# A change to a kernel

A Trainium2 kernel in Tile. Each change is traced through the code before it is run; then its result is given, and at the end why.

## The inputs

From the reference program:

~~~python
D_MODEL = 1024
BATCH = 1
SEQ = 1024
DEPTH = 1
D_MIX = D_MODEL
M_HEADS = 4
M_DH = 96
M_W = M_HEADS * M_DH
M_CHUNK = 64
M_CONV = 4
A_HEADS = 6
A_KV = 2
A_DH = 64
A_W = A_HEADS * A_DH
A_KVW = A_KV * A_DH
WINDOW = 128
S_HEADS = 4
S_DH = 64
S_W = S_HEADS * S_DH
S_BLOCK = 128
EPS = 1e-6
SPLITS = (M_W, M_W, M_HEADS, M_HEADS, M_W,
          A_W, A_KVW, A_KVW, A_W,
          S_W, S_W, S_W, S_W)
N_IN = int(sum(SPLITS))
OFFSETS = tuple(int(o) for o in np.cumsum(SPLITS)[:-1])
DEPTH_2 = 2
N_EVEN = (DEPTH_2 + 1) // 2
N_ODD = DEPTH_2 // 2
NSA_HEADS = 8
HEAD_DIM = 64
KV_GROUPS = 2
HEADS_PER_GROUP = NSA_HEADS // KV_GROUPS
N_BRANCH = 3
CMP_BLOCK = 32
CMP_STRIDE = 16
CMP_HIDDEN = 128
SEL_BLOCK = 64
SEL_TOPK = 8
WINDOW_2 = 512
Q_BLOCK = 128
FORCE_BONUS = 1e4
NEG = -1e30
POOL_WIDTH = D_MODEL // 2
POOL_WINDOWS = (2, 4, 8, 16)
POOL_GROUPS = len(POOL_WINDOWS)
POOL_GROUP_DIM = POOL_WIDTH // POOL_GROUPS
NSA_WIDTH = NSA_HEADS * HEAD_DIM
CONV_WIDTH = 31
def setup_inputs(seed=0):
    out = dict(first_inputs(seed))
    for name, value in second_inputs(seed + 1).items():
        if name != "x":
            out[name + "_2"] = value
    return out
def setup_inputs(seed=0):
    import zlib
    import numpy as np
    out = dict(_drawn_inputs(seed))
    spreads = {}
    factors = {'g_post': 2.948,
     'm_conv_b': 6.396,
     'm_b_i': 64.0,
     'm_norm_g': 4.623,
     'm_skip': 7.615,
     'a_sinks': 43.937,
     'cmp_pos_k_2': 29.645,
     'conv_b_pw1_2': 6.078,
     'conv_b_dw_2': 3.332,
     'conv_ln_b_2': 6.388,
     'conv_b_pw2_2': 3.951,
     'cmp_pos_v_2': 3.131}
    for name, (base, spread) in spreads.items():
        noise = np.random.default_rng([zlib.crc32(name.encode()), seed]).standard_normal(out[name].shape)
        drawn = base * np.exp(spread * noise) if base else spread * noise
        out[name] = __import__('jax').numpy.asarray(drawn.astype(out[name].dtype))
    for name, factor in factors.items():
        out[name] = (out[name] * factor).astype(out[name].dtype)
    return out
~~~

## The kernel

This version passes the check below. Parts that the changes do not touch are left out, as marked.

~~~python
from contextlib import ExitStack
import concourse.bass as bass
import concourse.tile as tile
from concourse import mybir
from concourse._compat import with_exitstack
F32 = mybir.dt.float32
F32R = mybir.dt.float32r
AF = mybir.ActivationFunctionType
ALU = mybir.AluOpType
AX = mybir.AxisListType
PSUM = bass.MemoryType.PSUM
DRAM = bass.MemoryType.DRAM
P = 128
S = 1024
D = 1024
NT = S // P
KT = D // P
HS = S // 2
HT = HS // P
EPS = 1e-6
BIG = 1e33
M_H, M_D = 4, 96
A_H = 6
# ... lines 24 to 33 left out
SL_N = [2.0 ** (-8.0 * h / N_H) for h in range(1, N_H + 1)]
POOL_TAPS = 9
AHEAD, LATE = 2, 1
ORDER = (0, 1, 2, 3, 5, 6, 7, 4)
PM = 3
# ... lines 39 to 44 stand in the diff
        self.ctx = ctx
    def pool(self, ctx, name, bufs=1, side=None, **kw):
        if side:
            with self.tc.using_default_side(side):
                return ctx.enter_context(self.tc.tile_pool(name=name, bufs=bufs, reuse_waits="tile", **kw))
        return ctx.enter_context(self.tc.tile_pool(name=name, bufs=bufs, reuse_waits="tile", **kw))
    def setup(self):
        nc, I = self.nc, self.I
        ctx = self.ctx
        self.dr = ctx.enter_context(self.tc.tile_pool(name="dr", bufs=1, space=DRAM))
        cn = self.cn = self.pool(ctx, "cn")
# ... lines 56 to 60 left out
        ident = self.ident = cn.tile([P, P], F32, name="ident")
        nc.gpsimd.memset(ident, 1.0)
        nc.gpsimd.affine_select(ident, ident, pattern=[[-1, P]], compare_op=ALU.is_equal, fill=0.0,
                                base=0, channel_multiplier=1)
        ones = self.ones = cn.tile([P, P], F32, name="ones")
# ... lines 66 to 68 left out
    def psa(self, name="pa"):
        return self.psA.tile([P, 512], F32, name=name, tag="a")
    def pst(self):
        return self.psT.tile([P, 512], F32, name="pT", tag="t")
    def split(self, hi, lo, src):
        self.last_split = (self.nc.scalar.activation(hi, src, AF.Copy).ins,
                           self.nc.vector.tensor_tensor(lo, src, hi.bitcast(F32), op=ALU.subtract).ins)
    def mm3(self, ps, a, b, first, last):
        mm = self.nc.tensor.matmul
        mm(ps, a[0], b[0], start=first, stop=False)
        mm(ps, a[0], b[1], start=False, stop=False)
        mm(ps, a[1], b[0], start=False, stop=last)
    def kview(self, w, c0, c1):
        return w.rearrange("(k p) c -> p k c", p=P)[:, :, c0:c1]
    def rstd(self, ss, n, eps_tile, scale):
        nc = self.nc
        r = self.small.tile([P, n], F32, name="rstd", tag=f"rstd{n}", bufs=4)
        nc.scalar.activation(r, ss, AF.Sqrt, scale=scale, bias=eps_tile)
        nc.vector.reciprocal(r, r)
        return r
    def row_rstd(self, x, pool):
        nc = self.nc
        junk = pool.tile([P, D], F32, name="junk", tag="junk", bufs=1)
        ss = self.small.tile([P, 1], F32, name="ss", tag="ss", bufs=4)
        nc.scalar.activation(junk, x, AF.Square, accum_out=ss)
        return self.rstd(ss, 1, self.eps, 1.0 / D)
    def to_t(self, X, src, i, kts, k0=0):
        nc = self.nc
        for g in range(0, kts, 4):
# ... lines 98 to 177 stand in the diff
            pool = self.pool(st, "gate", 1, side="right")
            wv = I["w_mod"][0].rearrange("(k p) c -> k p c", p=P)
            acc = pool.tile([P, D], F32, name="gacc")
            for k in range(KT):
                w = pool.tile([P, D], F32, name="wg", tag="wg", bufs=3)
                nc.sync.dma_start(w, wv[k][:, 2 * D:])
                c = self.cT[:, k:k + 1]
                if k == 0:
                    nc.gpsimd.tensor_scalar(acc, w, c, 1.0, op0=ALU.mult, op1=ALU.mult)
# ... lines 187 to 199 left out
    def block1(self):
        nc, I = self.nc, self.I
        win = I["w_in"][0]
        self.stP = ExitStack()
        self.psP = self.pool(self.stP, "psP", 2, space=PSUM)
        self.rst = ExitStack()
        self.xs = [self.pool(self.rst, f"xs{j}") for j in range(2)]
# ... lines 207 to 215 stand in the diff
        aq = yp.tile([P, 3, S], F32, name="aq")
# ... lines 217 to 233 stand in the diff
        def proj_h(W, ev, hf):
            ps = self.psP.tile([P, 512], F32, name="pt", tag="p")
            self.half_t(X[hf], W, slice(0, P), ps)
            with self.tc.high_priority(offset=PRIO):
                ev(ps, hf, slice(hf * HS, hf * HS + HS))
        def proj(segs, ev):
            W = load(segs)
            for hf in range(2):
                proj_h(W, ev, hf)
        def cols(c):
            return [self.kview(win, c, c + P)]
# ... lines 245 to 248 left out
                v = self.wr.tile([P, HS], F32, name="vst", tag="vst", bufs=2)
# ... lines 250 to 260 left out
        def to_mv(t3):
            def put(pv, ii):
                o = 0
                while o < P:
                    h, r = divmod(t3 * P + o, M_D)
                    n = min(M_D - r, P - o)
# ... lines 267 to 276 stand in the diff
                c = lambda j: mpar[:, j * 3 + t3:j * 3 + t3 + 1]
                nc.vector.tensor_scalar(cu[:, t3], mu[:, 0:S], c(0), c(4), op0=ALU.mult, op1=ALU.add)
# ... lines 279 to 291 stand in the diff
            nc.gpsimd.memset(mu[:, 0:3], 0.0)
            proj(cols(2 * P), put_mu(mu))
            conv(2, mu)
        sta = ExitStack()
        ap = self.pool(sta, "b1a", 1)
        KA = ap.tile([P, 2, S], F32R, name="KA")
        VA = ap.tile([P, NT, 2, P], F32R, name="VA")
        stm = ExitStack()
        mp = self.pool(stm, "b1m", 1)
# ... lines 301 to 304 left out
        for t3 in range(3):
# ... lines 306 to 325 left out
        self.psT = self.pool(pst, "psTs", 2, space=PSUM)
# ... lines 327 to 344 left out
        for t3 in range(3):
# ... lines 346 to 349 left out
        late = [(heads(1800 + 64 * r), zgate(aq[:, r])) for r in range(3)] + \
            [(cols(2952 + m * P), zgate(sq[:, m])) for m in range(2)]
        for n, x in zip(GATES, late):
            with self.tc.issue_after(avs[n]):
                proj(*x)
        self.wst.close()
        self.stP.close()
        self.open_ring(self.rst, 2240)
# ... lines 358 to 368 stand in the diff
        sto = ExitStack()
        op = self.pool(sto, "b1o", 1)
# ... lines 371 to 391 stand in the diff
                nc.sync.dma_start(xi, I["x"][0, i * P:(i + 1) * P, :])
                nc.vector.scalar_tensor_tensor(x[:, i], x[:, i], r, ggp, op0=ALU.mult, op1=ALU.mult)
                nc.gpsimd.tensor_tensor(x[:, i], x[:, i], xi, op=ALU.add)
                nc.sync.dma_start(self.x_d[i], x[:, i])
            NX.append(self.prep_half(x, hf, I["mix_norm_2"][0], op))
        sto.close()
        return NX
    def gate_weights(self, pool, win):
        nc = self.nc
        raw = pool.tile([P, KT, 8], F32, name="gwr", tag="gwr", bufs=1)
        nc.sync.dma_start(raw, self.kview(win, 768, 776))
        W = pool.tile([P, KT, 40], F32R, name="gw", tag="gw", bufs=1)
        for c in range(0, 32, 8):
# ... lines 405 to 416 stand in the diff
        nc.sync.dma_start(self.gt_d[:, hf * HS:hf * HS + HS], g)
    def mlstm(self, cu, mv, mpar, st):
        nc, I = self.nc, self.I
        mp = self.pool(st, "ml", 1)
        H, DD, L = M_H, M_D, P
        R = NT * H
        HC = 2
        GS = HC * P
        ident = self.ident
# ... lines 426 to 445 left out
        rows = mp.tile([P, H * GS], F32, name="mrows", tag="mq", bufs=2)
# ... lines 447 to 453 left out
        nc.scalar.activation(t1, t1, AF.Exp, scale=-1.0)
        nc.scalar.activation(t1, t1, AF.Ln, bias=1.0)
# ... lines 456 to 464 left out
        M = mp.tile([1, NT + 1, H], F32, name="M")
# ... lines 466 to 473 left out
        pc = psm("pc2")
# ... lines 475 to 483 left out
        wi, ws, em = zf, t1, lf
        nc.vector.tensor_tensor(a, b, mt, op=ALU.subtract)
        nc.scalar.activation(wi, a, AF.Exp, bias=mg[:, 0:1])
        nc.scalar.activation(ws, u, AF.Exp, bias=mg[:, 1:2])
        nc.scalar.activation(em, mt, AF.Exp, scale=-1.0)
# ... lines 489 to 491 left out
        cols = mp.tile([P, 4, NT, H], F32, name="cols")
# ... lines 493 to 529 left out
        Y = {}
        def chunk(c, E):
# ... lines 532 to 534 left out
            if cc == 0:
                Y[gr] = mp.tile([P, HC, H, W1], F32, name="my", tag="my")
# ... lines 537 to 565 left out
        def normal(gr):
            y = Y[gr]
            stat = lambda n: mp.tile([P, HC, H], F32, name=n, tag=n)
            rd, ss, f = stat("rd"), stat("mss"), stat("mf")
            nc.scalar.activation(rd, y[:, :, :, DD], AF.Abs)
            nc.vector.tensor_tensor(rd, rd, cols[:, 3, gr * HC:gr * HC + HC], op=ALU.max)
            nc.vector.reciprocal(rd, rd)
            yn = mp.tile([P, HC * H * DD], F32, name="yn", tag="yn").rearrange("p (c e) -> p c e", c=HC)
            ynv = yn.rearrange("p c (h d) -> p c h d", h=H)
            nc.scalar.activation(ynv, y[:, :, :, :DD], AF.Square)
            nc.vector.tensor_reduce(ss, ynv, axis=AX.X, op=ALU.add)
            nc.vector.tensor_tensor(f, rd, rd, op=ALU.mult)
            nc.vector.tensor_tensor(f, f, ss, op=ALU.mult)
            nc.scalar.activation(f, f, AF.Sqrt, scale=1.0 / DD, bias=self.eps)
            nc.vector.reciprocal(f, f)
            nc.vector.tensor_tensor(f, f, rd, op=ALU.mult)
            nc.vector.tensor_tensor(ynv, y[:, :, :, :DD], f[:, :, :, None].to_broadcast([P, HC, H, DD]), op=ALU.mult)
            t = slice(gr * GS, gr * GS + GS)
            for ct in range(3):
                pu = psm("pu")
                for cc in range(HC):
                    nc.tensor.transpose(pu[:, cc * P:cc * P + P], yn[:, cc, ct * P:ct * P + P], ident)
                nc.vector.scalar_tensor_tensor(cu[:, ct, t], pu[:, :GS], mpar[:, 15 + ct:16 + ct], cu[:, ct, t], op0=ALU.mult, op1=ALU.add)
# ... lines 589 to 593 left out
    def pipelined(self, units, ahead, late=1):
        pend, wait = [], []
        def steps(s, x):
            for t, o in s(x):
                wait.append((o, t()))
                if len(wait) > late:
                    o, y = wait.pop(0)
# ... lines 601 to 609 left out
    def swa(self, aq, KA, VA):
        nc, I = self.nc, self.I
        st = ExitStack()
        sp = self.pool(st, "swa", 1)
        W = 2 * P
# ... lines 615 to 619 left out
        ns = self.bcast_rows(sp, "nsink", I["a_sinks"], A_H)
        nc.vector.tensor_scalar(ns, ns, -1.0, None, op0=ALU.mult)
        Q = {}
        def a_unit(i, g):
# ... lines 624 to 630 left out
            for r in range(N):
# ... lines 632 to 637 left out
                nc.scalar.activation(L[:, r, :w], L[:, r, :w], AF.Exp, scale=-1.0, bias=nm[:, 0, r:r + 1],
                                     accum_out=sm[:, 0, r:r + 1])
# ... lines 640 to 663 left out
    def stick(self, sq, SK, SV, avs):
        nc = self.nc
        st = ExitStack()
# ... lines 667 to 720 left out
    def load_x(self, x):
        for i in range(NT):
            self.nc.sync.dma_start(x[:, i], self.x_d[i])
    def open_ring(self, st, slot, side="left", raws=3):
        self.slot = slot
        self.wq = self.pool(st, "wq", raws, side=side)
        self.ws = [self.pool(st, f"wr{j}", 1, side=side) for j in range(2)]
    def ring_parts(self):
        self.ws.append(self.ws.pop(0))
        p = self.ws[-1]
        return (p.tile([P, self.slot], F32R, name="whi", tag="whi"), p.tile([P, self.slot], F32R, name="wlo", tag="wlo"))
    def xhalf(self):
        self.xs.append(self.xs.pop(0))
        p = self.xs[-1]
        return (p.tile([P, KT, HS], F32R, name="xh", tag="xh"), p.tile([P, KT, HS], F32R, name="xl", tag="xl"))
    def ring_w(self, segs, kt, c):
        nc = self.nc
        hi, lo = self.ring_parts()
        kp = max(1, (self.slot // 2) // c)
        for k0 in range(0, kt, kp):
            kn = min(kp, kt - k0)
            raw = self.wq.tile([P, self.slot // 2], F32, name="wraw", tag="wraw")
            rv = raw[:, :kn * c].rearrange("p (k c) -> p k c", c=c)
            o = 0
            for s in segs:
                n = s.shape[2]
                nc.sync.dma_start(rv[:, :, o:o + n], s[:, k0:k0 + kn, :])
                o += n
            self.split(hi[:, k0 * c:(k0 + kn) * c], lo[:, k0 * c:(k0 + kn) * c], raw[:, :kn * c])
        return (hi[:, :kt * c].rearrange("p (k c) -> p k c", c=c), lo[:, :kt * c].rearrange("p (k c) -> p k c", c=c))
    def ring_p(self, pieces, c0, c):
        nc = self.nc
# ... lines 753 to 776 stand in the diff
        return t
    def prep_half(self, x, hf, src, pool):
        nc = self.nc
        gain = self.load_gain(pool, src)
        X = self.xhalf()
        for i in range(HT):
            xi = x[:, hf * HT + i]
            xr = pool.tile([P, D], F32, name="xr", tag="xr", bufs=2)
            ss = self.small.tile([P, 1], F32, name="ss", tag="ss", bufs=4)
            nc.scalar.activation(xr, xi, AF.Square, accum_out=ss)
            r = self.rstd(ss, 1, self.eps, 1.0 / D)
            nc.vector.scalar_tensor_tensor(xr, xi, r, gain, op0=ALU.mult, op1=ALU.mult)
            self.to_t(X, xr, i, KT)
        return X
    def add_x(self, x, hf):
        nc = self.nc
        def ev(p, i, c0):
            xv = x[:, hf * HT + i, c0:c0 + p.shape[1]]
# ... lines 795 to 801 stand in the diff
        mids = []
        for f in range(f0, f0 + fn):
            if f - f0 in hooks:
                hooks[f - f0]()
            W = self.ring_w([self.kview(wg, f * P, f * P + P), self.kview(wu, f * P, f * P + P)], KT, 256)
            mh = mp.tile([P, HS], F32R, name="mh", tag="mh", bufs=5)
# ... lines 808 to 814 stand in the diff
            nc.vector.tensor_tensor(sl, pu, sl, op=ALU.mult)
            self.split(mh, ml, sl)
        dv = wd[f0 * P:(f0 + fn) * P].rearrange("(k p) c -> p k c", p=P)
        add = self.add_x(x, hf)
        wcols = lambda n: self.ring_w([dv[:, :, n * 512:n * 512 + 512]], fn, 512)
        def down(W, n, i):
            ps = self.psa("pdn")
            t = slice(i * P, i * P + P)
            for k in range(fn):
                self.mm3(ps, (mids[k][0][:, t], mids[k][1][:, t]), (W[0][:, k], W[1][:, k]), k == 0, k == fn - 1)
            add(ps, i, n * 512)
        if done:
            Ws = [wcols(n) for n in range(2)]
            for i in range(HT):
                for n in range(2):
                    down(Ws[n], n, i)
                done(hf * HT + i)
        else:
            for n in range(2):
                W = wcols(n)
                for i in range(HT):
                    down(W, n, i)
    def conf_setup(self, cp, z):
        nc, I = self.nc, self.I
        self.wdw = cp.tile([P, KT, CONV], F32, name="wdw")
        self.par = cp.tile([P, 40], F32, name="cpar")
# ... lines 841 to 860 left out
    def conf_pw1(self, X, hf, z, mp):
        nc, par = self.nc, self.par
        w1 = self.I["conv_w_pw1_2"][0]
        nc.gpsimd.tensor_copy(z[:, :, :CONV - 1], self.halo)
        for m in range(KT):
            W = self.ring_w([self.kview(w1, m * P, m * P + P), self.kview(w1, D + m * P, D + m * P + P)], KT, 256)
            pa, pg = self.psa("pa1"), self.psa("pg1")
# ... lines 868 to 875 left out
    def conf_dw(self, z, tp, m):
        nc = self.nc
        tap = lambda j: self.wdw[:, m, j:j + 1]
        acc = self.psD.tile([P, HS], F32, name="pdw", tag="d")
# ... lines 880 to 899 left out
    def conf_center(self, z, S1, tp):
        nc = self.nc
        c = z[:, :, CONV - 1:]
        mu = self.psD.tile([P, HS], F32, name="pmu", tag="d")
        nc.tensor.matmul(mu, self.inv, S1, start=True, stop=True)
        S2 = tp.tile([P, HS], F32, name="S2", tag="S1", bufs=1)
        for m in range(KT):
            nc.vector.tensor_tensor(c[:, m], c[:, m], mu, op=ALU.subtract)
            if m == 0:
                nc.scalar.activation(S2, c[:, m], AF.Square)
            else:
                q = tp.tile([P, HS], F32, name="prd", tag="prd", bufs=2)
                nc.scalar.activation(q, c[:, m], AF.Square)
                nc.gpsimd.tensor_tensor(S2, S2, q, op=ALU.add)
        return S2
    def conf_act(self, z, S2):
        nc, par = self.nc, self.par
        c = z[:, :, CONV - 1:]
        vr = self.psD.tile([P, HS], F32, name="pvr", tag="d")
        for i in range(HT):
            nc.tensor.matmul(vr[:, i:i + 1], S2[:, i * P:i * P + P], self.inv[:, 0:1], start=True, stop=True)
        rs = self.rstd(vr[:, 0:HT], HT, self.e5, 1.0)
        rb = self.psD.tile([P, HS], F32, name="prb", tag="d")
        for i in range(HT):
            nc.tensor.matmul(rb[:, i * P:i * P + P], rs[:, i:i + 1].to_broadcast([P, P]), self.ident, start=True, stop=True)
        X = self.xhalf()
        for m in range(KT):
            nc.vector.tensor_tensor(c[:, m], c[:, m], rb, op=ALU.mult)
            nc.scalar.activation(c[:, m], c[:, m], AF.Silu, scale=par[:, 24 + m:25 + m], bias=par[:, 32 + m:33 + m])
            self.split(X[0][:, m], X[1][:, m], c[:, m])
        return X
    def tail(self, x, mixX, W):
        nc, I = self.nc, self.I
        st = ExitStack()
        cp = self.pool(st, "cfc", 1, side="right")
        z = cp.tile([P, KT, CONV - 1 + HS], F32, name="z")
# ... lines 936 to 942 stand in the diff
            for i in range(hf * HT, hf * HT + HT):
                nc.gpsimd.tensor_tensor(x[:, i], x[:, i], b, op=ALU.add)
# ... lines 945 to 954 stand in the diff
                F1 = self.prep_half(x, 1, fn(0), mp)
        C0 = self.prep_half(x, 0, I["mix_norm_2"][1], mp)
        self.ffn_chunk(x, F1, 1, 0, 0, mp)
        self.conf_pw1(C0, 0, z, mp)
        bias2(0)
        ln = {}
        def ln1():
            ln["S1"] = self.conf_sum(z, mp)
        def ln2():
            ln["S2"] = self.conf_center(z, ln["S1"], mp)
        def ln3():
            ln["X"] = self.conf_act(z, ln["S2"])
        for c in range(1, nch):
            self.ffn_chunk(x, F1, 1, 0, c, mp, {1: ln2, 2: ln3} if c == nch - 1 else {})
            if c == nch - 3:
                dw(0, KT)
# ... lines 971 to 988 stand in the diff
            if c == 0:
                for i in range(HT):
                    self.final(x, i, gain, mp)
        st.close()
    def final(self, x, i, gain, pool):
        nc = self.nc
        t = pool.tile([P, D], F32, name="xr", tag="xr", bufs=2)
        ss = self.small.tile([P, 1], F32, name="ss", tag="ss", bufs=4)
        nc.scalar.activation(t, x[:, i], AF.Square, accum_out=ss)
        r = self.rstd(ss, 1, self.eps, 1.0 / D)
        nc.vector.scalar_tensor_tensor(t, x[:, i], r, gain, op0=ALU.mult, op1=ALU.mult)
        nc.sync.dma_start(self.out[0, i * P:(i + 1) * P, :], t)
    def nsa(self, X):
        nc, I = self.nc, self.I
        win = I["nsa_w_in_2"][0]
        st = ExitStack()
# ... lines 1005 to 1012 left out
        def proj_t(W, cols, ev, halves=(0, 1)):
# ... lines 1014 to 1027 left out
        for hf in range(2):
# ... lines 1029 to 1051 left out
        W = self.ring_w([self.kview(win, 512, 768)], KT, 256)
# ... lines 1053 to 1062 left out
        W = self.ring_w(q_cols(2), KT, 256)
# ... lines 1064 to 1069 left out
        W = self.ring_w([self.kview(win, 896, 1024), self.kview(win, 1152, 1304)], KT, 280)
# ... lines 1071 to 1094 left out
        self.xs = [self.pool(self.str_, "xt0")]
# ... lines 1096 to 1098 left out
        def mixed(hf):
            t = slice(hf * HS, hf * HS + HS)
            X = self.xhalf()
            for m in range(4):
                self.split2(X[0][:, m], X[1][:, m], q[:, m, t])
                self.split2(X[0][:, 4 + m], X[1][:, 4 + m], u[:, m, t])
            return X
        mx = [mixed(0)]
        sta.close()
        self.stA = ExitStack()
        self.psA = self.pool(self.stA, "psA2", 4, space=PSUM)
        self.psD = self.pool(self.stA, "psD", 2, space=PSUM)
# ... lines 1111 to 1117 stand in the diff
        st.close()
        return mx, W
    def split2(self, hi, lo, src):
        self.nc.scalar.activation(hi, src, AF.Copy)
        self.nc.vector.tensor_tensor(lo, src, hi.bitcast(F32), op=ALU.subtract)
    def kstack(self, dst, p):
        nc = self.nc
        a, b = slice(0, 64), slice(64, 128)
# ... lines 1126 to 1128 left out
    def qstack(self, pool, q, n, tag, mirror=None):
        nc = self.nc
        H = pool.tile([P, 2, n, P], F32R, name="QH", tag=tag + "h", bufs=2)
# ... lines 1132 to 1141 left out
    def qk(self, ps, Q, g, r, kk, stop=True):
        own = slice(g * 64, g * 64 + 64)
        self.nc.tensor.matmul(ps, Q[0][:, g, r], kk, start=True, stop=False)
        self.nc.tensor.matmul(ps, Q[1][own, g, r], kk[own], start=False, stop=stop)
    def turned(self, pool, src, n, bufs=3):
        nc = self.nc
        ps = self.psT.tile([P, 512], F32, name="pTa", tag="t")
        for r in range(n):
            nc.tensor.transpose(ps[:, r * P:r * P + P], src(r), self.ident)
        H = pool.tile([P, n * P], F32R, name="PTh", tag="PTh", bufs=bufs)
# ... lines 1152 to 1158 left out
        nc, I = self.nc, self.I
# ... lines 1160 to 1187 left out
        hf = hd.rearrange("p g n -> p (g n)")
# ... lines 1189 to 1216 left out
        for hf in range(2):
# ... lines 1218 to 1230 left out
    def nsa_cmp(self, sp, q, gt, CK, chosen):
# ... lines 1232 to 1237 left out
        rv = sp.tile([P, 1], F32, name="rv")
        nc.gpsimd.memset(rv, 1.0)
        nc.gpsimd.affine_select(rv, rv, pattern=[[0, 1]], compare_op=ALU.is_ge, fill=0.0, base=-31, channel_multiplier=1)
# ... lines 1241 to 1299 left out
        self.psT = self.pool(st, "psTn", 3, space=PSUM)
# ... lines 1301 to 1392 left out
        mx, W = n.nsa(n.block1())
# ... lines 1394 to 1406 left out
def kernel(**inputs):
# ... lines 1408 to 1412 left out
    arrays, I = {}, {}
    for name in _INS:
        a = _np.ascontiguousarray(inputs[name])
        arrays[f"in_{name}_dram"] = a
        I[name] = nc.dram_tensor(f"in_{name}_dram", a.shape, mybir.dt.from_np(a.dtype), kind="ExternalInput").ap()
# ... lines 1418 to 1422 left out
~~~

## The check

Each version is built for the chip and then run in the instruction-level simulator with its race detector on. The run must end, and the outputs must be finite and agree with the reference within bounds. A version can fail by a data race, a semaphore race, a deadlock, NaN or inf, wrong values, a read of memory that it has not written, or a refusal by the build. The simulator fills memory that was never written with NaN and refuses most reads of bytes that still belong to an earlier tile. Tile gives a tile its slot at its first write; tiles of one tag take their slots in the order in which the code first writes them, while other ready work may be reordered; a deadlock over slots is found when the kernel is built. The race detector takes semaphore waits and drains, with what follows from them, as order. Queue order serves between TensorE's matmuls and transposes, except in the row-tile case below; on another engine it does not order a compute instruction's write after an earlier compute instruction's read, whatever the distance. It also counts as data races, when nothing orders them, two engines on one PSUM bank and 32-partition quadrant, reads included; two matmuls from different row tiles of one tiling mode into one bank and quadrant; and two Pool instructions in which different Q7 cores both read or both write the same 16 partitions, the cores being counted from each operand's start partition. A wait on an engine's compute instruction covers its earlier compute instructions. Most reads of SBUF or PSUM bytes last written under another tensor's name are refused, padding included.

## Change 1, to the kernel above

~~~diff
--- before.py
+++ after.py
@@ -39,6 +39,7 @@
 CA = 2
 PRIO = 1500
 GATES = (0, 0, 4, 12, 24)
+PE_ROWS = (3, 7)
 class Net:
     def __init__(self, ctx, tc, I, out):
         self.tc, self.nc, self.I, self.out = tc, tc.nc, I, out
@@ -98,80 +99,126 @@
             n = min(4, kts - g)
             ps = self.pst().rearrange("p (k t) -> p k t", t=P)
             for j in range(n):
-                nc.tensor.transpose(ps[:, j, :], src[:, (g + j) * P:(g + j + 1) * P], self.ident)
+                self.last_T = nc.tensor.transpose(ps[:, j, :], src[:, (g + j) * P:(g + j + 1) * P], self.ident).ins
             sl = (slice(None), slice(k0 + g, k0 + g + n), slice(i * P, i * P + P))
             self.split(X[0][sl], X[1][sl], ps[:, :n])
     def bcast_rows(self, pool, name, src, n):
         t = pool.tile([P, n], F32, name=name)
         self.nc.sync.dma_start(t, bass.AP(tensor=src.tensor, offset=src.offset, ap=[[0, P], [1, n]]))
         return t
-    def modulated(self, st):
+    def modulated(self, st, load, part):
         nc, I = self.nc, self.I
         pool = self.pool(st, "mod", 1, side="right")
-        row = pool.tile([32, P], F32, name="modr")
+        row = pool.tile([32, P], F32, name="modr", tag="modr")
         nc.sync.dma_start(row[0:8], I["c"].rearrange("o (k p) -> (o k) p", p=P))
         nc.sync.dma_start(row[8:24], I["b_mod"][:, :2 * D].rearrange("o (k p) -> (o k) p", p=P))
         nc.sync.dma_start(row[24:32], I["g_pre"].rearrange("o (k p) -> (o k) p", p=P))
         xt = pool.tile([P, KT, S], F32, name="xt")
         nc.scalar.activation(row[0:8], row[0:8], AF.Silu)
-        ps = self.psP.tile([P, 512], F32, name="pc", tag="p")
+        ps = self.psX.tile([P, 512], F32, name="pc", tag="m", bufs=1)
         nc.tensor.transpose(ps[:, :32], row, self.ident[:32, :32])
         par = self.cn.tile([P, 32], F32, name="modp")
         nc.vector.tensor_copy(par, ps[:, :32])
         self.cT = par[:, 0:8]
         wv = I["w_mod"][0].rearrange("(k p) (s j c) -> p k s j c", p=P, s=3, c=256)
         SG = pool.tile([P, 2, KT], F32, name="SG")
-        X = [self.xhalf() for hf in range(2)]
+        X = self.X
+        xs = {}
+        def load_x(hf):
+            for i in range(hf * HT, hf * HT + HT):
+                t = xs[i] = pool.tile([P, D], F32, name="xin", tag="xin", bufs=4)
+                nc.sync.dma_start(t, I["x"][0, i * P:(i + 1) * P, :])
         def normal(hf):
             for i in range(hf * HT, hf * HT + HT):
-                t = pool.tile([P, D], F32, name="xin", tag="xin", bufs=4)
-                nc.sync.dma_start(t, I["x"][0, i * P:(i + 1) * P, :])
+                t = xs[i]
                 r = self.row_rstd(t, pool)
                 nc.vector.tensor_scalar(t, t, r, None, op0=ALU.mult)
                 for g in range(0, KT, 4):
-                    ps = self.psX.tile([P, 512], F32, name="pT", tag="x").rearrange("p (j t) -> p j t", t=P)
+                    ps = self.psX.tile([P, 512], F32, name="pT", tag="x", bufs=2).rearrange("p (j t) -> p j t", t=P)
                     for j in range(4):
                         nc.tensor.transpose(ps[:, j, :], t[:, (g + j) * P:(g + j + 1) * P], self.ident)
                     nc.scalar.activation(xt[:, g:g + 4, i * P:i * P + P], ps, AF.Copy)
-        def scaled(hf, k):
-            sh, g = SG[:, 0, k:k + 1], SG[:, 1, k:k + 1]
-            v = xt[:, k, hf * HS:hf * HS + HS]
-            nc.scalar.activation(X[hf][0][:, k], v, AF.Identity, scale=g, bias=sh)
-            nc.vector.tensor_scalar(v, v, g, sh, op0=ALU.mult, op1=ALU.add)
-            nc.vector.tensor_tensor(X[hf][1][:, k], v, X[hf][0][:, k].bitcast(F32), op=ALU.subtract)
-        normal(0)
-        for j in range(4):
-            w = pool.tile([P, KT, 512], F32, name="wm", tag="wm", bufs=3)
+        def scaled(hf, k0, k1):
+            for k in range(k0, k1):
+                sh, g = SG[:, 0, k:k + 1], SG[:, 1, k:k + 1]
+                v = xt[:, k, hf * HS:hf * HS + HS]
+                nc.scalar.activation(X[hf][0][:, k], v, AF.Identity, scale=g, bias=sh)
+                nc.gpsimd.tensor_scalar(v, v, g, sh, op0=ALU.mult, op1=ALU.add)
+                nc.vector.tensor_tensor(X[hf][1][:, k], v, X[hf][0][:, k].bitcast(F32), op=ALU.subtract)
+        ws, A, M = {}, {}, {}
+        def load_w(j):
+            ws[j] = pool.tile([P, KT, 512], F32, name="wm", tag="wm", bufs=3)
             for k in range(0, KT, 4):
                 for s in range(2):
-                    last = nc.sync.dma_start(w[:, k:k + 4, s * 256:s * 256 + 256], wv[:, k:k + 4, s, j]).ins
-            pc = self.psX.tile([P, 512], F32, name="pcol", tag="x")
-            if j in (0, 3):
-                acc = pool.tile([P, 512], F32, name="macc", tag="macc", bufs=2)
-                nc.vector.tensor_scalar(acc, w[:, 0], par[:, 0:1], None, op0=ALU.mult)
-                for k in range(1, KT):
+                    nc.sync.dma_start(ws[j][:, k:k + 4, s * 256:s * 256 + 256], wv[:, k:k + 4, s, j])
+        def sums(j):
+            w = ws[j]
+            acc = A[j] = pool.tile([P, 512], F32, name="macc", tag="macc", bufs=2)
+            pm = self.psX.tile([P, 512], F32, name="pm", tag="m", bufs=1)
+            n = 0
+            for k in range(KT):
+                if k in PE_ROWS:
+                    nc.tensor.matmul(pm[:1], par[:, k:k + 1], w[:, k], start=k == PE_ROWS[0], stop=k == PE_ROWS[-1])
+                elif n == 0:
+                    nc.vector.tensor_scalar(acc, w[:, k], par[:, k:k + 1], None, op0=ALU.mult)
+                    n = 1
+                else:
                     nc.vector.scalar_tensor_tensor(acc, w[:, k], par[:, k:k + 1], acc, op0=ALU.mult, op1=ALU.add)
-                for b in range(4):
-                    nc.tensor.matmul(pc[:, b:b + 1], acc[:, b * P:b * P + P], self.ones[:, 0:1], start=True, stop=True)
-            else:
-                pm = self.psP.tile([P, 512], F32, name="pm", tag="p")
-                for k in range(KT):
-                    nc.tensor.matmul(pm[:1], par[:, k:k + 1], w[:, k], start=k == 0, stop=k == KT - 1)
-                mr = pool.tile([1, 512], F32, name="mrow", tag="mrow")
-                nc.vector.tensor_copy(mr, pm[:1])
-                for b in range(4):
-                    nc.tensor.matmul(pc[:, b:b + 1], mr[:, b * P:b * P + P], self.ones[0:1, 0:1], start=True, stop=True)
+            mr = M[j] = pool.tile([1, 512], F32, name="mrow", tag="mrow", bufs=2)
+            nc.scalar.activation(mr, pm[:1], AF.Copy)
+        def shifts(j):
+            acc, mr = A[j], M[j]
+            pc = self.psX.tile([P, 512], F32, name="pcol", tag="m", bufs=1)
+            for b in range(4):
+                nc.tensor.matmul(pc[:, b:b + 1], acc[:, b * P:b * P + P], self.ones[:, 0:1], start=True, stop=False)
+                nc.tensor.matmul(pc[:, b:b + 1], mr[:, b * P:b * P + P], self.ones[0:1, 0:1], start=False, stop=True)
             kk = slice(2 * j, 2 * j + 2)
             nc.vector.tensor_tensor(SG[:, :, kk], pc[:, 0:4].rearrange("p (s b) -> p s b", s=2),
                                     par[:, 8:24].rearrange("p (s k) -> p s k", s=2)[:, :, kk], op=ALU.add)
             nc.vector.scalar_tensor_tensor(SG[:, 1, kk], SG[:, 1, kk], 1.0, par[:, 24 + 2 * j:26 + 2 * j], op0=ALU.add, op1=ALU.mult)
-            for k in range(2 * j, 2 * j + 2):
-                scaled(0, k)
-        with self.tc.issue_after(last):
-            normal(1)
-        for k in range(KT):
-            scaled(1, k)
-        return X
+        load_x(0)
+        load_w(0)
+        load(0)
+        load(1)
+        normal(0)
+        load_w(1)
+        load_x(1)
+        load(2)
+        rows = pool.tile([32, P], F32, name="modr", tag="modr")[:21]
+        nc.sync.dma_start(rows[0:12], I["m_conv_w"][0].rearrange("j (t d) -> (j t) d", d=P))
+        for o, n in ((12, "m_conv_b"), (15, "m_norm_g"), (18, "m_skip")):
+            nc.sync.dma_start(rows[o:o + 3], I[n][0].rearrange("(t d) -> t d", d=P))
+        load_w(2)
+        sums(0)
+        shifts(0)
+        scaled(0, 0, 2)
+        sums(1)
+        part(0, 0, 2, (0, 1))
+        shifts(1)
+        normal(1)
+        scaled(0, 2, 4)
+        part(0, 2, 4, (0, 1))
+        sums(2)
+        part(0, 0, 4, (2,))
+        scaled(1, 0, 4)
+        shifts(2)
+        load_w(3)
+        scaled(0, 4, 6)
+        sums(3)
+        part(1, 0, 2, (1, 2))
+        shifts(3)
+        scaled(1, 4, 6)
+        part(0, 4, 6, (0, 1, 2))
+        part(1, 2, 4, (1, 2))
+        part(1, 4, 6, (1, 2))
+        scaled(0, 6, 8)
+        part(0, 6, 8, (0, 1, 2))
+        scaled(1, 6, 8)
+        ps = self.psX.tile([P, 512], F32, name="pc", tag="m", bufs=1)
+        nc.tensor.transpose(ps[:, :21], rows, self.ident[:21, :21])
+        self.mpar = self.cn.tile([P, 21], F32, name="mpar")
+        nc.vector.tensor_copy(self.mpar, ps[:, :21])
+        part(1, 6, 8, (1, 2))
     def gate_row(self):
         nc, I = self.nc, self.I
         with ExitStack() as st:
@@ -207,9 +254,37 @@
         self.wst = ExitStack()
         self.open_ring(self.wst, 1024, raws=2)
         self.wr = self.pool(self.wst, "wm", 2)
+        smu = ExitStack()
+        mup = self.pool(smu, "b1mu", 1)
+        mus = [mup.tile([P, S + 3], F32, name="mu", tag="mu", bufs=2) for t3 in range(2)]
+        for mu in mus:
+            nc.gpsimd.memset(mu[:, 0:3], 0.0)
         sx = ExitStack()
-        self.psX = self.pool(sx, "psX", 3, space=PSUM)
-        X = self.modulated(sx)
+        self.psX = self.pool(sx, "psX", 2, space=PSUM)
+        psY = self.pool(sx, "psY", 3, space=PSUM)
+        X = self.X = [self.xhalf() for hf in range(2)]
+        Ws, ps = {}, {}
+        def start_load(n):
+            Ws[n] = self.gate_weights(self.wr, win) if n == 0 else self.ring_w([self.kview(win, (n - 1) * P, n * P)], KT, P)
+        def start_part(hf, k0, k1, ns):
+            for n in ns:
+                if k0 == 0:
+                    ps[hf, n] = self.psP.tile([P, 512], F32, name="pt", tag="p") if n < 2 - hf else \
+                        psY.tile([P, 512], F32, name="pt", tag="y")
+                p = ps[hf, n]
+                for k in range(k0, k1):
+                    f, l = k == 0, k == KT - 1
+                    if n == 0:
+                        for e in range(2):
+                            nc.tensor.matmul(p[:40], Ws[0][:, k], X[hf][e][:, k], start=f and e == 0, stop=l and e == 1)
+                    else:
+                        self.mm3(p, (Ws[n][0][:, k], Ws[n][1][:, k]), (X[hf][0][:, k], X[hf][1][:, k]), f, l)
+                if k1 == KT:
+                    if n == 0:
+                        self.gates(p, hf)
+                    else:
+                        nc.scalar.activation(mus[n - 1][:, 3 + hf * HS:3 + hf * HS + HS], p, AF.Copy)
+        self.modulated(sx, start_load, start_part)
         sx.close()
         sty = ExitStack()
         yp = self.pool(sty, "b1y", 1, side="right")
@@ -217,17 +292,10 @@
         sq = yp.tile([P, 2, S], F32, name="sq")
         cu = yp.tile([P, 3, S], F32, name="cu")
         aqs = yp.tile([P, 3], F32, name="aqs")
-        mpar = yp.tile([P, 21], F32, name="mpar")
-        r21 = self.wr.tile([P, HS], F32, name="r21", tag="vst", bufs=2)[:21, :P]
+        mpar = self.mpar
         for r in range(3):
             for g in range(2):
                 nc.gpsimd.memset(aqs[g * 64:g * 64 + 64, r:r + 1], -0.125 / SL_A[3 * g + r])
-        nc.sync.dma_start(r21[0:12], I["m_conv_w"][0].rearrange("j (t d) -> (j t) d", d=P))
-        for o, n in ((12, "m_conv_b"), (15, "m_norm_g"), (18, "m_skip")):
-            nc.sync.dma_start(r21[o:o + 3], I[n][0].rearrange("(t d) -> t d", d=P))
-        ps = self.psP.tile([P, 512], F32, name="pc", tag="p")
-        nc.tensor.transpose(ps[:, :21], r21, self.ident[:21, :21])
-        nc.vector.tensor_copy(mpar, ps[:, :21])
         def load(segs):
             with self.tc.high_priority(offset=PRIO):
                 return self.ring_w(segs, KT, P)
@@ -267,10 +335,7 @@
                     nc.scalar.activation(mv[:, ii, h, r:r + n], pv[:, :, o:o + n], AF.Copy)
                     o += n
             return put
-        with ExitStack() as smu:
-            mup = self.pool(smu, "b1mu", 1)
-            Wg = self.gate_weights(self.wr, win)
-            mus = [mup.tile([P, S + 3], F32, name="mu", tag="mu", bufs=2) for t3 in range(2)]
+        with smu:
             def put_mu(mu):
                 return lambda p, hf, t: nc.scalar.activation(mu[:, 3 + t.start:3 + t.stop], p, AF.Copy)
             def conv(t3, mu):
@@ -279,13 +344,7 @@
                 for j in range(1, 4):
                     nc.vector.scalar_tensor_tensor(cu[:, t3], mu[:, j:j + S], c(j), cu[:, t3], op0=ALU.mult, op1=ALU.add)
                 nc.scalar.activation(cu[:, t3], cu[:, t3], AF.Silu)
-            Ws = [self.ring_w(cols(t3 * P), KT, P) for t3 in range(2)]
-            for mu in mus:
-                nc.gpsimd.memset(mu[:, 0:3], 0.0)
-            for hf in range(2):
-                self.gates(X[hf], Wg, hf)
-                for W, mu in zip(Ws, mus):
-                    proj_h(W, put_mu(mu), hf)
+            start_part(1, 0, KT, (0,))
             for t3 in range(2):
                 conv(t3, mus[t3])
             mu = mup.tile([P, S + 3], F32, name="mu", tag="mu", bufs=2)
@@ -358,11 +417,11 @@
         self.stA = ExitStack()
         self.psA = self.pool(self.stA, "psA", 5, space=PSUM)
         self.psT = self.pool(self.stA, "psTa", 3, space=PSUM)
-        ysrc = [cu[:, 0], cu[:, 1], cu[:, 2], sq[:, 0], sq[:, 1], aq[:, 0], aq[:, 1], aq[:, 2]]
+        ysrc = [cu[:, 0], cu[:, 1], cu[:, 2], aq[:, 0], aq[:, 1], aq[:, 2], sq[:, 0], sq[:, 1]]
         Y = []
         for hf in range(2):
             Yh = self.xhalf()
-            for k in (0, 1, 2, 5, 6, 7, 3, 4):
+            for k in range(KT):
                 self.split2(Yh[0][:, k], Yh[1][:, k], ysrc[k][:, hf * HS:hf * HS + HS])
             Y.append(Yh)
         sty.close()
@@ -371,21 +430,15 @@
         ggp = self.bcast_rows(op, "ggp", self.gg_d, D)
         x = op.tile([P, NT, D], F32, name="x")
         wo = I["w_out"][0]
-        pieces = [[(slice(0, P), 0, 3, wo[0:384].rearrange("(k p) c -> p k c", p=P)),
-                   (slice(0, P), 3, 1, wo[768:896].rearrange("(k p) c -> p k c", p=P))],
-                  [(slice(0, P), 0, 1, wo[896:1024].rearrange("(k p) c -> p k c", p=P))] +
-                  [(slice(g * 64, g * 64 + 64), 1, 3, wo[384 + 192 * g:576 + 192 * g].rearrange("(k p) c -> p k c", p=64))
-                   for g in range(2)]]
+        rows = lambda a, p, n: wo[a:a + p * n].rearrange("(k p) c -> p k c", p=p)
+        full = slice(0, P)
+        groups = lambda r, k, n: [(slice(g * 64, g * 64 + 64), k, n, rows(384 + 192 * g + 64 * r, 64, n)) for g in range(2)]
+        pieces = [[(full, 0, 2, rows(0, P, 2))], [(full, 0, 1, rows(2 * P, P, 1))] + groups(0, 1, 1),
+                  groups(1, 0, 2), [(full, 0, 2, rows(768, P, 2))]]
         NX = []
         for hf in range(2):
-            for c0 in range(0, D, 256):
-                W = self.ring_p(pieces, c0, 256)
-                for i in range(HT):
-                    ps = self.psa("pn")
-                    t = slice(i * P, i * P + P)
-                    for n, k in enumerate((0, 1, 2, 5, 6, 7, 3, 4)):
-                        self.mm3(ps[:, :256], (Y[hf][0][:, k, t], Y[hf][1][:, k, t]), (W[0][:, k], W[1][:, k]), n == 0, n == KT - 1)
-                    nc.scalar.activation(x[:, hf * HT + i, c0:c0 + 256], ps[:, :256], AF.Copy)
+            self.half_n(Y[hf], lambda n, c0: self.ring_p(pieces[2 * n:2 * n + 2], c0, 512),
+                        lambda p, i, c0: nc.scalar.activation(x[:, hf * HT + i, c0:c0 + 512], p, AF.Copy))
             for i in range(hf * HT, hf * HT + HT):
                 xi = op.tile([P, D], F32, name="xin", tag="xin", bufs=2)
                 r = self.row_rstd(x[:, i], op)
@@ -405,12 +458,8 @@
             nc.scalar.activation(W[:, :, c:c + 8], raw, AF.Copy)
         nc.vector.tensor_tensor(W[:, :, 32:40], raw, W[:, :, 0:8].bitcast(F32), op=ALU.subtract)
         return W
-    def gates(self, X, W, hf):
-        nc = self.nc
-        ps = self.psP.tile([P, 512], F32, name="pt", tag="p")
-        for k in range(KT):
-            for e in range(2):
-                nc.tensor.matmul(ps[:40], W[:, k], X[e][:, k], start=k == 0 and e == 0, stop=k == KT - 1 and e == 1)
+    def gates(self, ps, hf):
+        nc = self.nc
         g = self.wr.tile([8, HS], F32, name="gst", tag="vst", bufs=2)
         nc.scalar.activation(g, ps[32:40], AF.Copy)
         nc.vector.tensor_tensor(g, ps[0:8], g, op=ALU.add)
@@ -753,24 +802,30 @@
         hi, lo = self.ring_parts()
         for n, piece in enumerate(pieces):
             raw = self.wq.tile([P, self.slot // 2], F32, name="wraw", tag="wraw")
-            rv = raw[:, :4 * c].rearrange("p (k c) -> p k c", c=c)
+            rv = raw[:, :2 * c].rearrange("p (k c) -> p k c", c=c)
             for rows, k0, kn, view in piece:
                 nc.sync.dma_start(rv[rows, k0:k0 + kn], view[:, :, c0:c0 + c])
-            s = slice(n * 4 * c, (n + 1) * 4 * c)
-            self.split(hi[:, s], lo[:, s], raw[:, :4 * c])
-        return (hi[:, :KT * c].rearrange("p (k c) -> p k c", c=c), lo[:, :KT * c].rearrange("p (k c) -> p k c", c=c))
+            s = slice(n * 2 * c, (n + 1) * 2 * c)
+            self.split(hi[:, s], lo[:, s], raw[:, :2 * c])
+        n = 2 * len(pieces) * c
+        return (hi[:, :n].rearrange("p (k c) -> p k c", c=c), lo[:, :n].rearrange("p (k c) -> p k c", c=c))
     def half_t(self, X, W, cols, ps):
         for k in range(KT):
             self.mm3(ps, (W[0][:, k, cols], W[1][:, k, cols]), (X[0][:, k], X[1][:, k]), k == 0, k == KT - 1)
-    def half_n(self, X, w, n, evac, c=256, ahead=None):
-        for c0 in range(0, n, c):
-            W = ahead if c0 == 0 and ahead else self.ring_w([self.kview(w, c0, c0 + c)], KT, c)
-            for i in range(HT):
-                ps = self.psa("pn")
-                t = slice(i * P, i * P + P)
-                for k in range(KT):
-                    self.mm3(ps[:, :c], (X[0][:, k, t], X[1][:, k, t]), (W[0][:, k], W[1][:, k]), k == 0, k == KT - 1)
-                evac(ps[:, :c], i, c0)
+    def half_n(self, X, parts, evac, ahead=None):
+        for c0 in range(0, D, 512):
+            ps = [self.psa("pn") for i in range(HT)]
+            for n in range(2):
+                W = ahead if ahead and c0 == n == 0 else parts(n, c0)
+                for i in range(HT):
+                    t = slice(i * P, i * P + P)
+                    for k in range(4):
+                        self.mm3(ps[i], (X[0][:, 4 * n + k, t], X[1][:, 4 * n + k, t]), (W[0][:, k], W[1][:, k]),
+                                 n == k == 0, n == 1 and k == 3)
+                    if n == 1:
+                        evac(ps[i], i, c0)
+    def square(self, w):
+        return lambda n, c0: self.ring_w([self.kview(w, c0, c0 + 512)[:, 4 * n:4 * n + 4]], 4, 512)
     def load_gain(self, pool, src):
         t = pool.tile([P, D], F32, name="gain", tag="gain", bufs=1)
         self.nc.sync.dma_start(t, bass.AP(tensor=src.tensor, offset=src.offset, ap=[[0, P], [1, D]]))
@@ -795,7 +850,7 @@
             nc.vector.tensor_tensor(xv, p, xv, op=ALU.add)
         return ev
     FCH = (4, 4, 4, 4, 3, 3)
-    def ffn_chunk(self, x, X, hf, layer, c, mp, hooks={}, done=None):
+    def ffn_chunk(self, x, X, hf, layer, c, mp, hooks={}, done=None, behind=None):
         nc, I = self.nc, self.I
         wg, wu, wd = I["ffn_w_gate_2"][layer], I["ffn_w_up_2"][layer], I["ffn_w_down_2"][layer]
         f0, fn = sum(self.FCH[:c]), self.FCH[c]
@@ -808,7 +863,10 @@
             ml = mp.tile([P, HS], F32R, name="ml", tag="ml", bufs=5)
             mids.append((mh, ml))
             pg, pu = self.psa("pg"), self.psa("pu")
-            self.half_t(X, W, slice(0, P), pg)
+            with ExitStack() as st:
+                if behind and f == f0 + fn - 1:
+                    st.enter_context(self.tc.issue_after(behind))
+                self.half_t(X, W, slice(0, P), pg)
             sl = mp.tile([P, HS], F32, name="sl", tag="sl", bufs=2)
             nc.scalar.activation(sl, pg, AF.Silu)
             self.half_t(X, W, slice(P, 2 * P), pu)
@@ -936,7 +994,7 @@
         mp = self.pool(st, "mid", 1, side="right")
         fn = lambda l: I["ffn_norm_2"][l]
         nch = len(self.FCH)
-        wmo, wp2 = I["mix_w_out_2"][0], I["conv_w_pw2_2"][0]
+        wmo, wp2 = self.square(I["mix_w_out_2"][0]), self.square(I["conv_w_pw2_2"][0])
         b2 = I["conv_b_pw2_2"]
         def bias2(hf):
             b = self.load_gain(mp, b2)
@@ -945,10 +1003,10 @@
         def dw(a, b):
             for m in range(a, b):
                 self.conf_dw(z, mp, m)
-        self.half_n(mixX[0], wmo, D, self.add_x(x, 0), ahead=W)
+        self.half_n(mixX[0], wmo, self.add_x(x, 0), ahead=W)
         self.conf_setup(cp, z)
         F0 = self.prep_half(x, 0, fn(0), mp)
-        self.half_n(mixX[1], wmo, D, self.add_x(x, 1))
+        self.half_n(mixX[1], wmo, self.add_x(x, 1))
         for c in range(nch):
             self.ffn_chunk(x, F0, 0, 0, c, mp)
             if c == 0:
@@ -971,18 +1029,19 @@
                 ln1()
         Y0 = ln["X"]
         C1 = self.prep_half(x, 1, I["mix_norm_2"][1], mp)
-        self.half_n(Y0, wp2, D, self.add_x(x, 0))
+        self.half_n(Y0, wp2, self.add_x(x, 0))
         G0 = self.prep_half(x, 0, fn(1), mp)
         self.conf_pw1(C1, 1, z, mp)
         bias2(1)
         for c in range(nch):
-            self.ffn_chunk(x, G0, 0, 1, c, mp, {1: ln2, 2: ln3} if c == nch - 2 else {})
+            if c == nch - 1:
+                G1 = self.prep_half(x, 1, fn(1), mp)
+            self.ffn_chunk(x, G0, 0, 1, c, mp, {1: ln2, 2: ln3} if c == nch - 2 else {}, behind=self.last_T if c == nch - 1 else None)
             if c == nch - 4:
                 dw(0, KT)
                 ln1()
             if c == nch - 2:
-                self.half_n(ln["X"], wp2, D, self.add_x(x, 1))
-        G1 = self.prep_half(x, 1, fn(1), mp)
+                self.half_n(ln["X"], wp2, self.add_x(x, 1))
         gain = self.load_gain(mp, I["final_norm_2"])
         for c in range(nch):
             self.ffn_chunk(x, G1, 1, 1, c, mp, done=(lambda i: self.final(x, i, gain, mp)) if c == nch - 1 else None)
@@ -1111,7 +1170,7 @@
         self.psT = self.pool(self.stA, "psT", 2, space=PSUM)
         self.open_ring(self.str_, 2048)
         self.xs.insert(0, self.pool(self.str_, "xt1"))
-        W = self.ring_w([self.kview(I["mix_w_out_2"][0], 0, 256)], KT, 256)
+        W = self.square(I["mix_w_out_2"][0])(0, 0)
         a, b = self.last_split
         with self.tc.issue_after(a), self.tc.issue_after(b):
             mx.append(mixed(1))
~~~

### Trace

1. Hunks in order.
- `PE_ROWS = (3, 7)`: a constant.
- `to_t` stores `self.last_T`, the last transpose's instruction.
- `modulated`: callbacks `load`/`part`; new psX tag "m" (1 bank), with "x" now at 2; `mrow` at 2 bufs; second "modr" tile; `scaled` moves one operation to GpSimd; `mpar` in `cn`.
- `block1`: `mup` opened early, `psY` (3 banks), `start_load`, `start_part`.
- `mpar`/`r21` removal; the `smu` block loses most of its loads and projections.
- `ysrc` reordered, `pieces` in four parts, `half_n` with 512 columns.
- `gates` takes a finished PSUM tile.
- `ring_p`, `half_n`, `square` rewritten.
- `ffn_chunk` gains `behind`.
- `tail`: `square` weights; G1's `prep_half` moves before G0's last chunk.
- `nsa`: first `W` by `square`.

2. PSUM banks in `block1`: psP 2, psX "m" 1 and "x" 2, psY 3, so 8. Who holds what? `n < 2 - hf` gives (0,0) and (0,1) to psP, and (0,2), (1,1), (1,2) to psY. (1,0) comes after `sx.close()` and takes psP's first bank once `gates(p, 0)` has read it. Five open groups sit in five banks, so no group's start clears another's bits.

3. Tag "m" holds, in order, pc, pm0, pcol0, pm1, pcol1, pm2, pcol2, pm3, pcol3, pc. Each `sums(j)` copies pm to `mr` before `shifts(j)` opens pcol, and no other "m" tile comes between. One slot suffices.
In `shifts`, `acc` with `start=True` and then `mr` with `start=False` go to column b. The next b's start clears bits over the bank, but the earlier columns are finished and the Trainium skill's PSUM page says only bits are cleared, not data. The K=128 and K=1 matmuls are different tiling modes, not two row tiles of one mode. `sums` covers all eight k: 3 and 7 on TensorE, k=0 as the first `tensor_scalar`, the rest added.

4. Is X written before each `part`? `scaled(0,0,2)` precedes `part(0,0,2,...)`. `scaled(1,0,4)` follows `normal(1)` and `shifts(1)`, so SG columns 0 to 3 exist. `scaled(0,6,8)` follows `shifts(3)`, and `scaled(1,6,8)` precedes `part(1,6,8,(1,2))`. Each (hf, n) covers k 0 to 7 once, and (1,0) does so in `start_part(1, 0, KT, (0,))`. Order is sound.

5. GpSimd's `tensor_scalar(v, v, g, sh...)` touches SBUF only. ScalarE's earlier read of `v` is a dependency that Tile tracks. Does the later `aqs` memset, starting at partition 64, race with these Pool writes if it reuses those bytes? The memset must wait for the DVE subtract that read `v`, and that subtract waited for the Pool write, so an order follows.

6. "modr" second tile: DMAs write 12+3+3+3 = 21 rows, and the transpose reads `rows[:21]`. Its slot is freed by the early transpose of `row`. `wm` has 3 slots; `load_w(3)` takes slot 0 after `sums(0)`. `load_x(1)` takes `xin` slots freed by `normal(0)`, which needs nothing queued behind it. Nothing stalls.

7. Space during `modulated`, in bytes: mod 111168 (xt 32768, wm 49152, xin 16384, junk 4096, macc 4096, mrow 4096, modr 512, SG 64); xs 65536; ring 4096+16384; wr 256+1280+4096; mu 2×4108. That sums to 211032 against about 212800. In `cn`, ident, ones, modp and mpar add 1236, for 212268. The rest of `cn`, the `small` pool and padding are in lines left out, so the total cannot be closed; a refusal remains possible.

8. Output projection: n=0 uses Y slots cu0, cu1, cu2, aq0. Pieces 0 and 1 give wo[0:256], wo[256:384] and rows 384+192g of 64. n=1 uses aq1, aq2, sq0, sq1; `groups(1,0,2)` gives rows 448+192g in two blocks of 64, then wo[768:1024]. Rows match. `raw` holds 1024 of 1120, hi 2048 of 2240. In the tail, `square` fills 4×512 = 2048 of 2048. `half_n` holds four banks; psA has 5, psA2 has 4, and each is evacuated in order. Values agree.

9. Tail: which half buffer does G1 get? `xhalf` rotates `self.xs`, and `nsa` leaves [xt0, xt1] after the second `mixed`. The calls then go F0 xt0, F1 xt1, C0 xt0, Y0 xt1, C1 xt0, G0 xt1, Y1 (`ln3` in chunk nch-2) xt0, G1 xt1. Each pool has one buffer, so G1's `xh`/`xl` need the slots of G0. In the old text G1 was prepared after the loop, when G0 had no readers left. Now it comes before chunk 5, which still reads G0.

10. Does that alone block? G0's release depends on all its accessors, chunk 5's `half_t` included. Those matmuls could run ahead of G1's splits, as other ready work may be reordered. So the move alone only delays G1.

11. Now `behind`. `prep_half` runs `to_t(X, xr, i, KT)` for i = 0..3, with g = 0 and 4: eight `pst()` tiles. `psT` was opened with 2 bufs. `self.last_T` is the fourth transpose of the eighth tile. The first trips put tiles 1 and 2 into the two banks. Tile 3 needs bank 1 back, which needs `self.split(X[0][sl], X[1][sl], ps[:, :n])` of tile 1 to run, and that is the first write of G1's `xh` and `xl`. It needs G0's slots.
G0 is released after the last `half_t(X, W, ...)` of chunk 5. There FCH is 3, so at f = f0+2 `st.enter_context(self.tc.issue_after(behind))` puts all pg matmuls behind `last_T`, which belongs to tile 8. Tile 8 needs tile 6 evacuated, hence split 1 done.

12. The ring closes: split 1 waits for G0's release, that for pg's matmuls at f0+2, those for `last_T`, that for a psT bank, and that for split 1. Could a third half buffer break it? No printed line adds one to `self.xs`; left-out lines are not guessed at. The edge is a NoSync edge on TensorE, yet it is still an ordering that the scheduler must keep, so no reordering escapes.

13. Weighing: the projection rework and the new `block1` schedule close, with the SBUF total of step 7 the open risk. The slot cycle of steps 9 to 12 does not depend on timing: G1 shares G0's only slots while G0's last readers are placed behind G1's last transpose, with two psT banks for eight tiles. The forecast is a deadlock over slots, found when the kernel is built.

Verdict before the run: it deadlocks (chance of passing: 6 in 100).

### Result

The version deadlocked.

~~~text
DeadlockException: Deadlock detected!
Tile gain_20860 (needed by I-20861, InstDMACopy from kernel.py::831) is waiting for a slot of tag 'gain' (without tag= or offset=, a tile's tag is its name) of pool 'mid' (bufs=1); all of that tag's slots are held by gain_20457.
Tile pT_20489 (needed by I-20490, InstMatmult from kernel.py::102) is waiting for a slot of tag 't' of pool 'psT' (bufs=2); all of that tag's slots are held by pT_20468, pT_20475.
Tile xh_20459 (needed by I-20473, InstActivation from kernel.py::75) is waiting for a slot of tag 'xh' (without tag= or offset=, a tile's tag is its name) of pool 'xt1' (bufs=1); all of that tag's slots are held by xh_17145.
Tile xr_20524 (needed by I-20526, InstActivation from kernel.py::841) is waiting for a slot of tag 'xr' (without tag= or offset=, a tile's tag is its name) of pool 'mid' (bufs=2); all of that tag's slots are held by xr_20482, xr_20503.
Tile whi_20806 (needed by I-20810, InstActivation from kernel.py::75) is waiting for a slot of tag 'whi' (without tag= or offset=, a tile's tag is its name) of pool 'wr1' (bufs=1); all of that tag's slots are held by whi_20683.
Tile wraw_20869 (needed by I-20870, InstDMACopy from kernel.py::796) is waiting for a slot of tag 'wraw' (without tag= or offset=, a tile's tag is its name) of pool 'wq' (bufs=3); all of that tag's slots are held by wraw_20808, wraw_20812, wraw_20864.
Tile whi_20862 (needed by I-20867, InstActivation from kernel.py::75) is waiting for a slot of tag 'whi' (without tag= or offset=, a tile's tag is its name) of pool 'wr0' (bufs=1); all of that tag's slots are held by whi_20752.
If the tiles on a line above must be live at the same time, raise bufs= for their tag or give some of them another tag.
  line 1478, in kernel: with _tile.TileContext(nc, schedule_with_timeline_sim=True) as tc:
~~~

## Trying a fix

Steps 9 to 12 found it: `xh_20459` is G1's tile in `xt1`, held by G0's `xh_17145`, while `pT_20489` waits behind `pT_20468` and `pT_20475`. G1 must take `xt0`, free after `half_n` has read `ln["X"]`; one extra rotation of `self.xs` keeps the early preparation and `behind`.

~~~diff
--- before.py
+++ after.py
@@ -1036,4 +1036,5 @@
         for c in range(nch):
             if c == nch - 1:
+                self.xs.append(self.xs.pop(0))
                 G1 = self.prep_half(x, 1, fn(1), mp)
             self.ffn_chunk(x, G0, 0, 1, c, mp, {1: ln2, 2: ln3} if c == nch - 2 else {}, behind=self.last_T if c == nch - 1 else None)
~~~

After `ln3` the list is [xt1, xt0]; the added rotation makes `xhalf` return xt0, whose last readers are the matmuls of `half_n` before chunk 5. No split then waits for G0, so both psT banks return and `last_T` can run. No tile or byte is added, and no later `xhalf` call follows. The open risk is a fault hidden behind the deadlock, chiefly a race in the new `block1` schedule. Chance of passing: 77 in 100.

The patched version passed the check.

The run confirms that G1 in `xt0` opens the cycle with the early `prep_half` and `behind` both kept; it ran in the check, not on a chip. The patch cures the fault for the check and gives up no part of the change. G1's splits now follow the readers of `ln["X"]`. The last of these readers feed the adds into `x` that `prep_half` reads at i = 3, so the splits of its earlier rows wait somewhat beyond their own adds.

## Why change 1 failed

Tile frees a slot only after the last accessor of its tile, and a NoSync edge from `issue_after` is an order that the scheduler must keep. So a reader of the old tile may not be placed behind an instruction that waits for the new tile's slot, either directly or, as `last_T` does here, through the `psT` slots that the splits into the new tile must free.

Before the change, G1 was prepared after the loop over G0's chunks, and no edge held a reader of G0 behind G1's transposes.

On a chip. The build stops while the instructions are being ordered, so no program exists and nothing reaches a chip.

The trace in hindsight. Steps 11 and 12 decided it: they count the turned tiles against the `psT` slots and find G0's readers placed behind `last_T`. Step 9 holds too, and the message names the pool that its list gives G1.

Step 7's open doubt, 212268 of about 212800 bytes plus left-out lines, is settled by the patched version, which leaves the tiles of `block1` as they were and passes. Whether the early G1 in G0's own pool, without the edge, only delays, as step 10 says, is not run.

To carry over. When a preparation is moved ahead of the last reader of the earlier half and an order edge ties that reader to it, write out which pool each `xhalf` call takes, and check whether the preparation can reach the edge's source instruction before the reader frees the slot.
